# A change to a kernel

A Trainium2 kernel in raw Bass for eight cores. Each change is traced through the code before it is run; then its result is given, and at the end why.

## The inputs

From the reference program:

~~~python
D_MODEL = 1024
BATCH = 8
SEQ = 2048
DEPTH = 1
N_HEADS = 8
HEAD_DIM = 128
ATTN_WIDTH = N_HEADS * HEAD_DIM
CONV_WIDTH = D_MODEL
CONV_K = 3
MOBA_BLOCK = 256
MOBA_TOPK = 3
QUERY_CHUNK = 64
D_FF = 2816
LN_EPS = 1e-5
ALPHA = (2.0 * DEPTH) ** 0.25
BETA = (8.0 * DEPTH) ** -0.25
SPLITS = (ATTN_WIDTH, 2 * ATTN_WIDTH, 3 * ATTN_WIDTH,
          3 * ATTN_WIDTH + CONV_WIDTH, 3 * ATTN_WIDTH + 2 * CONV_WIDTH,
          3 * ATTN_WIDTH + 3 * CONV_WIDTH)
PROJ_COLS = 3 * ATTN_WIDTH + 3 * CONV_WIDTH + 2 * D_MODEL
def setup_inputs(seed: int = 0) -> dict:
    key = jax.random.key(seed)
    ks = jax.random.split(key, 20)
    nrm = jax.random.normal
    L = DEPTH
    x = nrm(ks[0], (BATCH, SEQ, D_MODEL), jnp.float32)
    ffn1_w_up = nrm(ks[1], (L, D_MODEL, 2 * D_FF), jnp.float32) * D_MODEL ** -0.5
    ffn1_w_down = nrm(ks[2], (L, D_FF, D_MODEL), jnp.float32) * (D_FF ** -0.5 * BETA)
    ln1_g = 1.0 + 0.02 * nrm(ks[3], (L, D_MODEL), jnp.float32)
    ln1_b = 0.02 * nrm(ks[4], (L, D_MODEL), jnp.float32)
    col_scale = jnp.ones((PROJ_COLS,), jnp.float32).at[2 * ATTN_WIDTH:3 * ATTN_WIDTH].set(BETA)
    w_in = nrm(ks[5], (L, D_MODEL, PROJ_COLS), jnp.float32) * D_MODEL ** -0.5 * col_scale
    b_gate = 0.1 * nrm(ks[6], (L, 2 * D_MODEL), jnp.float32)
    conv_w = nrm(ks[7], (L, CONV_K, CONV_WIDTH), jnp.float32) * CONV_K ** -0.5
    conv_b = 0.02 * nrm(ks[8], (L, CONV_WIDTH), jnp.float32)
    w_proj_attn = nrm(ks[9], (L, ATTN_WIDTH, D_MODEL), jnp.float32) * ATTN_WIDTH ** -0.5
    w_proj_conv = nrm(ks[10], (L, CONV_WIDTH, D_MODEL), jnp.float32) * CONV_WIDTH ** -0.5
    w_out = nrm(ks[11], (L, D_MODEL, D_MODEL), jnp.float32) * (D_MODEL ** -0.5 * BETA)
    ln2_g = 1.0 + 0.02 * nrm(ks[12], (L, D_MODEL), jnp.float32)
    ln2_b = 0.02 * nrm(ks[13], (L, D_MODEL), jnp.float32)
    ffn2_w_up = nrm(ks[14], (L, D_MODEL, 2 * D_FF), jnp.float32) * D_MODEL ** -0.5
    ffn2_w_down = nrm(ks[15], (L, D_FF, D_MODEL), jnp.float32) * (D_FF ** -0.5 * BETA)
    ln3_g = 1.0 + 0.02 * nrm(ks[16], (L, D_MODEL), jnp.float32)
    ln3_b = 0.02 * nrm(ks[17], (L, D_MODEL), jnp.float32)
    return {"x": x, "ffn1_w_up": ffn1_w_up, "ffn1_w_down": ffn1_w_down,
            "ln1_g": ln1_g, "ln1_b": ln1_b, "w_in": w_in, "b_gate": b_gate,
            "conv_w": conv_w, "conv_b": conv_b, "w_proj_attn": w_proj_attn,
            "w_proj_conv": w_proj_conv, "w_out": w_out, "ln2_g": ln2_g, "ln2_b": ln2_b,
            "ffn2_w_up": ffn2_w_up, "ffn2_w_down": ffn2_w_down,
            "ln3_g": ln3_g, "ln3_b": ln3_b}
~~~

## The kernel

This version passes the check below. Parts that the changes do not touch are left out, as marked.

~~~python
from contextlib import ExitStack
import numpy as np
import concourse.bass as bass
import concourse.mybir as mybir
from concourse.bass_utils import run_bass_kernel_spmd
F32 = mybir.dt.float32
BF16 = mybir.dt.bfloat16
ALU = mybir.AluOpType
AF = mybir.ActivationFunctionType
AX = mybir.AxisListType
D = 1024
S = 2048
T = 512
NT = S // T
DFF = 2816
NJ = DFF // 128
NH = 8
ALPHA = 2.0 ** 0.25
LN_EPS = 1e-5
EPS_S = LN_EPS / (ALPHA * ALPHA)
C_FFN = 0.5 / ALPHA
C_MIX = 1.0 / ALPHA
SCALE = 128 ** -0.5
NSLOT = 7
NEG = -1.0e30
STAGES = ("U1", "D1", "K", "Q", "V", "C", "GP", "W", "U2", "D2")
STAGE_BLOCKS = {"U1": 352, "D1": 176, "K": 64, "Q": 64, "V": 64, "C": 192, "GP": 256, "W": 64, "U2": 352, "D2": 176}
# ... lines 28 to 32 left out
PANELS = _n
GP_ORDER = [("GA", 0, 0), ("GA", 0, 1)]
# ... lines 35 to 38 left out
GP_POS = {k: i for i, k in enumerate(GP_ORDER)}
def blocks_of(unit):
    kind = unit[0]
# ... lines 42 to 48 left out
    if kind in ("K", "Q", "W"):
# ... lines 50 to 55 left out
    if kind in ("GA", "PP"):
# ... lines 57 to 59 left out
def panel_key(unit, i):
    stage, blocks = blocks_of(unit)
    late = unit[0] == "D" and unit[1:3] == (2, 2) and unit[3] >= 8 - HELD
    return stage, unit[1], blocks[i] // 16, late
def pack_weights(inp):
    w_in = inp["w_in"][0]
    out = np.empty((PANELS, 128, 16, 128), np.float32)
    def put(stage, blk, sub):
        out[STAGE_PANEL0[stage] + blk // 16, :, blk % 16, :] = sub
    def group(stage, b0, W, col0, nk):
        for k in range(nk):
            put(stage, b0 + k, W[k * 128:(k + 1) * 128, col0:col0 + 128])
# ... lines 72 to 87 left out
    for c in range(8):
# ... lines 89 to 91 left out
        for u in range(2):
            group("GP", 8 * GP_POS["GA", c, u], w_in, 6144 + 1024 * u + c * 128, 8)
            W = inp["w_proj_attn" if u == 0 else "w_proj_conv"][0]
            group("GP", 8 * GP_POS["PP", c, u], W, c * 128, 8)
    return out.reshape(-1)
def pack_vec(inp):
    def col(v):
        return np.asarray(v, np.float32).reshape(-1, 128).T
    parts = [col(inp["ln1_g"][0]), col(inp["ln1_b"][0]), col(inp["ln2_g"][0]), col(inp["ln2_b"][0]),
             col(inp["ln3_g"][0]), col(inp["ln3_b"][0]), col(inp["b_gate"][0]),
             col(inp["conv_w"][0][0]), col(inp["conv_w"][0][1]), col(inp["conv_w"][0][2]),
             col(inp["conv_b"][0])]
    return np.ascontiguousarray(np.concatenate(parts, axis=1))
NV = 96
V_LN = [(0, 8), (16, 24), (32, 40)]
V_BG = 48
V_CW = (64, 72, 80)
V_CB = 88
NCST = 256 + 64
# ... lines 111 to 124 left out
def tanh_form(t, w, j):
    return (t, w) not in ((0, 1), (3, 2)) and ((t, w) != (1, 1) or j >= 8)
def bare(t, li):
    return t == 3 and li > 0
def rows_of(t):
    return [(h, s) for h in range(NH) for s in range(4)]
def row_chunks(t, s):
    return 4 * t + s + 1
def row_pieces(t, s):
    n = 128 * row_chunks(t, s)
    return [(k, min(512, n - k)) for k in range(0, n, 512)]
def row_exps(t, s):
    n = 128 * row_chunks(t, s)
    if t < 2:
        return [(0, n, 0, 0)]
    last = 512 * (len(row_pieces(t, s)) - 1)
    return [(k, min(256, n - k), k // 256, 0 if k < last else 1) for k in range(0, n, 256)]
def exp_of(t, s, p):
    return max(i for i, (k, n, _, _) in enumerate(row_exps(t, s)) if k < 512 * p + 512)
def score_parts(t, s):
    n = len(row_pieces(t, s))
    return (range(0, n), range(0)) if n <= 2 else (range(0, n - 1), range(n - 1, n))
def together(t):
    return (4, 4, 2, 1)[t]
def turned_at(t, h, s):
    if t == 0:
        return 2048 * (h % 2), 512, 128 * s
    if t == 3:
        return 2048 * (s % 2), 128, 0
    w = 128 * together(t)
    return 0, w, 128 * (s % together(t))
def turns_of(t, s):
    n = row_chunks(t, s)
    return [range(c, min(c + 8, n)) for c in range(0, n, 8)]
def stage_ffn(t, w):
    out = [("U", t, w, j, u) for j in range(NJ) for u in range(2)]
    return out + [("D", t, w, n, part) for n in range(8) for part in range(2)]
def with_norm(units, t, li, at, step, rows=True):
    pieces = {at: [("LM", t, li)], at + 1: [("LR", t, li)]}
    for c in range(8):
        pieces.setdefault(at + 2 + c * step, []).append(("LX", t, li, c))
        if rows:
            pieces[at + 2 + c * step].append(("LF", t, li, c))
    out = []
    for i, x in enumerate(units):
        out += pieces.pop(i, []) + [x]
    for i in sorted(pieces):
        out += pieces[i]
    return out
HELD = 4
def mixed(convs, ups):
    out = []
    convs, ups = list(convs), list(ups)
    step = max(1, len(ups) // max(1, len(convs)))
    while convs or ups:
        out += convs[:1] + ups[:step]
        convs, ups = convs[1:], ups[step:]
    return out
def fill_of(t):
    convs = [("C", t, c, p) for c in range(8) for p in range(3)]
    def ups(tt, w, j0=0):
        return [("U", tt, w, j, u) for j in range(j0, NJ) for u in range(2)]
    def downs(tt, w, n0=0, n1=8):
        return [("D", tt, w, n, part) for n in range(n0, n1) for part in range(2)]
    if t == 0:
        return mixed(convs[:8], ups(1, 1, 8)) + mixed(convs[8:], downs(1, 1))
    if t == 3:
        return mixed(convs, ups(2, 2)) + downs(2, 2, 0, 8 - HELD)
    out = mixed(convs[:12], ups(t - 1, 2)) + downs(t - 1, 2)
    return out + with_norm(mixed(convs[12:], ups(t + 1, 1)), t - 1, 2, 2, 4) + downs(t + 1, 1)
def stage_rows(t):
    rows = rows_of(t)
    fill = fill_of(t)
    weight = [11 if u[0] == "D" else 0 if u[0][0] == "L" else 8 for u in fill]
    total = sum(weight)
    done = 0
    out = []
    def turned(p, half):
        if half and len(turns_of(t, p[2])) == 1:
            return []
        return [("T",) + p + (half,), (("TD",) if half == 0 else ("TA",)) + p]
    def product(p):
        if t == 3:
            return [("PV",) + p, ("DV",) + p]
        g = together(t)
        return [("PV",) + p, ("AO", t, p[1], p[2] // g)] if p[2] % g == g - 1 else []
    def back(p):
        if t < 3:
            return []
        return [("OT",) + p] + ([("AO", t, p[1], p[2] // 2)] if p[2] % 2 == 1 else [])
    def scaled(p):
        return [("SC",) + p] if t < 3 else []
    p = pp = None
    for r, (h, s) in enumerate(rows):
        mine = []
        while fill and (done < total * (r + 1) / len(rows) or fill[0][0][0] == "L"):
            done += weight.pop(0)
            mine.append(fill.pop(0))
        row = (t, h, s)
        n = len(mine)
        cuts = (n + 2) // 3, (2 * n + 2) // 3
        if t in (0, 3) and any(u[0] == "D" for u in mine):
            cuts = 0, 1 if t == 0 else 2
        A, B, C = mine[:cuts[0]], mine[cuts[0]:cuts[1]], mine[cuts[1]:]
        out += [("S",) + row + (0,), ("S",) + row + (1,), ("RM",) + row + (0,), ("RM",) + row + (1,)]
        if t == 3:
            out += A + (turned(p, 0) if p else []) + (product(pp) if pp else []) + [("EX",) + row + (0,), ("EX",) + row + (1,)]
            out += [("E" if kept_back(u) else "EV",) + u for u in A] + B + (turned(p, 1) if p else []) + (back(pp) if pp else []) + C
            pp, p = p, row
            continue
        out += A + (product(pp) if pp else []) + [("EX",) + row + (0,), ("EX",) + row + (1,)]
        out += turned(p, 0) if p else []
        out += (scaled(row) if t == 0 else []) + B + (back(pp) if pp else [])
        out += turned(p, 1) if p else []
        out += (scaled(row) if t > 0 else []) + C
        pp, p = p, row
    last = [product(pp) + turned(p, 0), back(pp) + turned(p, 1), product(p), back(p)]
    return out + fill, last
def kept_back(u):
    return u[0] == "D" or (u[0] == "C" and u[3] == 1)
def plan():
    out = stage_ffn(0, 1)
    out += with_norm([("U", 1, 1, j, u) for j in range(8) for u in range(2)], 0, 0, 3, 1, False)
    for t in range(NT):
        kqv = [("K", t, h) for h in range(NH)] + [("Q", t, h) for h in range(NH)]
        kqv += [("V", t, i, sp) for i in range(4) for sp in range(2)]
        if t >= 2:
            kqv.append(("GS", t))
        if t > 0:
            kqv = with_norm(kqv, t - 1, 1, 3, 2)
        else:
            for c in range(8):
                kqv.insert(9 + 2 * c, ("LF", 0, 0, c))
        out += kqv
        rows, last = stage_rows(t)
        out += [("X", t)] + rows + [("X", None)]
        gp = [(k, t, c, u) for (k, c, u) in GP_ORDER]
        tail = []
        for x in last:
            tail += x + [gp.pop(0)]
        if t < 3:
            gp = with_norm(gp, t + 1, 0, 0, 2)
        out += tail + gp
        if t == 3:
            out += [("PL",)]
        out += [("W", t, n) for n in range(8)]
    held = [("D", 2, 2, n, part) for n in range(8 - HELD, 8) for part in range(2)]
    out += with_norm(held, 3, 1, 2, 0, False) + [("E",) + u for u in held]
    units = stage_ffn(3, 2)
    last = []
    for i, x in enumerate(units):
        last += [x] + ([("LF", 3, 1, (i - 3) // 2)] if 3 <= i < 19 and i % 2 else []) + ([("PL",)] if i == 2 * NJ - 1 else [])
    out += with_norm(last, 2, 2, 32, 2)
    out += [("LM", 3, 2), ("LR", 3, 2)] + [(k, 3, 2, c) for c in range(8) for k in ("LX", "LF")]
    return out
PLAN = plan()
TAKEN = {x[1:] for x in PLAN if x[0] == "E"}
TAKEN_V = {x[1:] for x in PLAN if x[0] in ("E", "EV")}
PANEL_FEED = []
PANEL_NO = {}
PANEL_END = {}
for _u in PLAN:
    _stage, _blocks = blocks_of(_u)
    for _i in range(len(_blocks)):
        _key = panel_key(_u, _i)
        if _key not in PANEL_NO:
            PANEL_NO[_key] = len(PANEL_FEED)
            PANEL_FEED.append(_key)
        PANEL_END[PANEL_NO[_key]] = (_u, _i)
class Signals:
    def __init__(self, nc, es, names, table):
        self.handle = {k: es.enter_context(nc.semaphore(k)) for k in names}
        self.count = dict.fromkeys(names, 0)
        self.known = table
        self.values = {}
    def sig(self, name, *key):
        self.count[name] += 1
        self.values[(name,) + key] = self.count[name]
        return self.handle[name], 1
    def landed(self, name, *key):
        self.count[name] += 16
        self.values[(name,) + key] = self.count[name]
        return self.handle[name], 16
    def at(self, name, *key):
        if self.known is None:
            return self.handle[name], 1
        return self.handle[name], self.known[(name,) + key]
SIGNALS = ["mm", "silu", "gh", "hid", "resid", "sq", "acc", "lnd", "xc", "msq", "rstd", "xhat", "xbn", "xfn", "kt", "ks", "km", "qv",
           "vva", "vvd", "gsel", "bmax", "negm", "bias", "expp", "psc", "ta", "td", "rec", "dv", "ao", "cvh", "halo_in", "ub",
           "halo_out", "tapa", "tap", "co", "sga", "gy", "mrg", "setup", "cons", "lntab", "xca", "xcd", "xfl", "vecl", "identl", "tril", "pastl"] + \
          ["xbl%d" % t for t in range(1, NT)] + ["xq%d" % c for c in range(8)] + ["slot%d" % i for i in range(NSLOT)] + \
          ["spw%d" % c for c in range(8)] + ["rl%d" % c for c in range(8)] + ["st%d" % c for c in range(8)]
def build_program(table):
    nc = bass.Bass("TRN2", target_bir_lowering=False)
    xT = nc.dram_tensor("xT", [D, S], F32, kind="ExternalInput").ap()
    wpk = nc.dram_tensor("wpk", [PANELS * 128 * 2048], F32, kind="ExternalInput").ap()
    vecd = nc.dram_tensor("vec", [128, NV], F32, kind="ExternalInput").ap()
    cstd = nc.dram_tensor("cst", [128, NCST], F32, kind="ExternalInput").ap()
    outT = nc.dram_tensor("outT", [D, S], F32, kind="ExternalOutput").ap()
    spill = [nc.dram_tensor("spill%d" % t, [8, 128, T], F32).ap() for t in range(NT)]
    xTv = xT.rearrange("(c p) s -> p c s", p=128)
    oTv = outT.rearrange("(c p) s -> p c s", p=128)
    with ExitStack() as es:
        def sb(name, shape, dt):
            return es.enter_context(nc.sbuf_tensor(name, shape, dt))
        G = Signals(nc, es, SIGNALS, table)
        sig, at, landed = G.sig, G.at, G.landed
        KT = sb("KT", [128, NH * S], BF16)
        VV = sb("VV", [128, S // 128, NH, 130], BF16)
        xf = sb("xf", [128, 8 * T], F32)
        xb = [sb("xb%d" % i, [128, 8, T], BF16) for i in range(2)]
        hF = sb("hF", [128, 24, T], BF16)
        qa = sb("qa", [128, NH, T], BF16)
        co = sb("co", [128, 8, T], BF16)
        ring = [sb("ring%d" % i, [128, 2048], BF16) for i in range(NSLOT)]
        P = [sb("P%d" % i, [128, S], BF16) for i in range(2)]
        PT = sb("PT", [128, 4096], BF16)
# ... lines 342 to 355 left out
        epst = sb("epst", [128, 2], F32)
# ... lines 357 to 367 left out
        scr = es.enter_context(nc.psum_tensor("scr", [128, 4 * T], F32))
        pbk = [scr[:, i * T:(i + 1) * T] for i in range(4)] + [es.enter_context(nc.psum_tensor("pb%d" % i, [128, T], F32)) for i in range(4, 8)]
# ... lines 370 to 374 left out
        def pt(t, h, s, c, n=1):
            o, w, q = turned_at(t, h, s)
            return PT[:, o + c * w:o + (c + n) * w].rearrange("p (c q) -> p c q", q=w)[:, :, q:q + 128]
        prod = pbk[5][:, 0:129]
        def scores_at(t, h, s, k0, n):
            o = T * ((4 * h + s) % 2) if t == 0 else 0
            return scr[:, o + k0:o + k0 + n]
        def kt(h):
            return KT[:, h * S:(h + 1) * S]
        def xfc(t, li, c):
            base = xf3 if t == 3 and li > 0 else xf
            return base[:, c * T:(c + 1) * T]
        def back(t, c):
            return xf3[:, c * T:(c + 1) * T] if t == 3 else hF[:, 8 + 2 * c:10 + 2 * c, :].rearrange("p a s -> p (a s)").bitcast(F32)
        def accs(t, li):
            if t == 3 and li > 0:
                return late[:, 0:T], late[:, T:2 * T]
            return acc1[:, :], acc2[:, :]
        def merged(t, c):
            return hF[:, c, :] if t < 3 else xb[0][:, c, :]
        def sq(n):
            return tb[2 + n % 2]
        def stat_after(src):
            kind, t, w = src
            return (t, 1) if kind == "W" else (t, 0 if w == 1 else 2)
        bank_of = {}
        freed_by = {}
        def take_bank(key, b, *freed):
            before = freed_by.get(b, ())
            freed_by[b] = freed
            bank_of[key] = b
            return b, before
        panel_freed = {}
        @block.tensor
        def _(e):
            banks = {"n": 0, "all": [0, 1, 2, 3, 6, 7]}
            def any_bank(key, *freed):
                b = banks["all"][banks["n"] % len(banks["all"])]
                banks["n"] += 1
                return take_bank(key, b, *freed)
            def open_bank(before):
                for f in before:
                    e.wait_ge(*at(*f))
            here = {"panel": -1}
            def weight(unit, i):
                blk = blocks_of(unit)[1][i]
                gi = PANEL_NO[panel_key(unit, i)]
                if gi == 0 and unit == ("U", 0, 1, 0, 0):
                    if i == 0:
                        e.wait_ge(*at("slot0", 0, "front"))
                elif here["panel"] != gi:
                    e.wait_ge(*at("slot%d" % (gi % NSLOT), gi))
                    here["panel"] = gi
                return gi, ring[gi % NSLOT], (blk % 16) * 128
            def group(unit, b, rhs, first=None, opens=True, closes=True):
                _, blocks = blocks_of(unit)
                last = len(blocks) - 1
                for i in range(len(blocks)):
                    gi, w, c0 = weight(unit, i)
                    if first:
                        first(i)
                    ins = e.matmul(pbk[b][:, :], lhsT=w[:, c0:c0 + 128], rhs=rhs(i), start=(opens and i == 0), stop=(closes and i == last),
                                   skip_group_check=not (opens and closes))
                    if i == last:
                        ins.then_inc(*sig("mm", *unit))
                    if PANEL_END[gi] == (unit, i):
                        if i < last:
                            ins.then_inc(*sig("mm", "panel", gi))
                            panel_freed[gi] = ("mm", "panel", gi)
                        else:
                            panel_freed[gi] = ("mm",) + unit
            def up(t, w, j, u):
# ... lines 447 to 454 left out
                if j == 0 and u == 0:
                    if w == 1 and t == 0:
                        def first(k):
                            e.wait_ge(*at("xca" if k % 2 == 0 else "xcd", k))
                    elif w == 1:
                        e.wait_ge(*at("xbl%d" % t))
                    else:
                        def first(k):
                            e.wait_ge(*at("xbn", t, 1, k))
                group(unit, b, lambda k: xb[t % 2][:, k, :], first)
            def down(t, w, n, part):
                unit = ("D", t, w, n, part)
# ... lines 467 to 469 left out
                else:
                    b = bank_of[unit] = bank_of["D", t, w, n, 0]
                def first(k):
                    if n == 0 and part == 1 and k >= 8:
                        e.wait_ge(*at("hid", t, w, 11 + k))
                if n == 0:
                    e.wait_ge(*at("hid", t, w, 10 + 8 * part))
                group(unit, b, lambda k: hF[:, 11 * part + k, :], first, part == 0, part == 1)
            def norm_sums(t, li):
                a1, a2 = accs(t, li)
                for m, a in enumerate((a1, a2)):
                    b, before = any_bank(("LM", t, li, m), (("xc", t, li, 7) if bare(t, li) else ("lnd", t, li, "nmr")) if m == 0 else ("lnd", t, li, "var"))
                    open_bank(before)
                    e.wait_ge(*at("acc", t, li, 7, m))
                    e.matmul(pbk[b][:, :], lhsT=onesf[:], rhs=a, start=True, stop=True).then_inc(*sig("mm", "LM", t, li, m))
            def keys(t, h):
                unit = ("K", t, h)
                b, before = any_bank(unit, ("kt", t, h), ("ks", t, h))
                open_bank(before)
                def first(k):
                    if h == 0:
                        e.wait_ge(*at("xbn", t, 0, k))
                group(unit, b, lambda k: xb[t % 2][:, k, :], first)
            def queries(t, h):
                unit = ("Q", t, h)
                b, before = any_bank(unit, ("qv", t, h))
                open_bank(before)
                group(unit, b, lambda k: xb[t % 2][:, k, :])
# ... lines 498 to 511 left out
            def gate_scores(t):
                b, before = any_bank(("GS", t), ("gsel", t, "Gm"))
                open_bank(before)
                e.wait_ge(*at("qv", t, NH - 1))
                e.wait_ge(*at("km", t))
                ins = None
                for sub in range(4):
                    for h in range(NH):
                        j = sub * 8 + h
                        ins = e.matmul(pbk[b][:, j * 8:(j + 1) * 8], lhsT=qa[:, h, sub * 128:(sub + 1) * 128],
                                       rhs=kmT[:, h, :], start=True, stop=True)
                ins.then_inc(*sig("mm", "GS", t))
            def scores(t, h, s, half):
                if (h, s, half) == (0, 0, 0):
                    e.wait_ge(*at("qv", t, NH - 1))
                    e.wait_ge(*at("kt", t, NH - 1))
                    if t == 0:
                        e.wait_ge(*at("identl"))
                        e.wait_ge(*at("tril"))
                pieces = row_pieces(t, s)
                q = qa[:, h, s * 128:(s + 1) * 128]
# ... lines 533 to 557 left out
            def weighted(t, h, s):
                r = 4 * h + s
                g = together(t)
                if (t, r) == (3, 0):
                    e.wait_ge(*at("setup", "vones"))
                if r == g - 1:
                    e.wait_ge(*at("vva", t, 3))
# ... lines 565 to 584 left out
            def turn_back(t, h, s):
                e.wait_ge(*at("dv", t, h, s))
                e.transpose(pback[:, (s % 2) * 128:(s % 2) * 128 + 128], ob[s % 2][:], identb[:]).then_inc(*sig("mm", "OT", t, h, s))
            def conv(t, c, p):
                unit = ("C", t, c, p)
                b, before = any_bank(unit, (("cvh", t, c), ("ub", t, c), ("co", t, c))[p])
                open_bank(before)
                group(unit, b, lambda k: xb[t % 2][:, k, :])
            def gate(t, c, u):
                unit = ("GA", t, c, u)
                b, before = any_bank(unit, ("sga", t, c, u))
                open_bank(before)
                group(unit, b, lambda k: xb[t % 2][:, k, :])
            def project(t, c, u):
                unit = ("PP", t, c, u)
                b, before = any_bank(unit, ("gy", t, c, u))
                open_bank(before)
                def first(k):
                    if c == 0:
                        e.wait_ge(*(at("ao", t, k, 0 if t < 2 else 1) if u == 0 else at("co", t, k)))
                group(unit, b, lambda k: (qa if u == 0 else co)[:, k, :], first)
            def out_proj(t, n):
                unit = ("W", t, n)
                b, before = any_bank(unit, ("resid", "W", t, 0, n))
                open_bank(before)
                def first(k):
                    if n == 0:
                        e.wait_ge(*at("mrg", t, k))
                group(unit, b, lambda k: merged(t, k), first)
            e.wait_ge(*at("setup", "ones"))
            for x in PLAN:
                kind = x[0]
                if kind == "U":
                    up(*x[1:])
                elif kind == "D":
                    down(*x[1:])
                elif kind == "LM":
                    norm_sums(*x[1:])
                elif kind == "K":
                    keys(*x[1:])
                elif kind == "Q":
                    queries(*x[1:])
                elif kind == "V":
                    values(*x[1:])
                elif kind == "GS":
                    gate_scores(*x[1:])
                elif kind == "X":
# ... lines 632 to 649 left out
        def _(e):
            free = {}
            def wait_free(buf):
                if buf in free:
                    e.wait_ge(*at(*free[buf]))
            def up_gate(t, w, j):
                i = j % 2
                e.wait_ge(*at("mm", "U", t, w, j, 0))
                wait_free(("tb", i))
                free["tb", i] = ("hid", t, w, j)
                pb = pbk[bank_of["U", t, w, j, 0]]
                if tanh_form(t, w, j):
                    e.activation(out=tb[i][:], in_=pb[:, :], func=AF.Tanh, scale=0.5).then_inc(*sig("silu", t, w, j))
                else:
                    e.activation(out=tb[i][:], in_=pb[:, :], func=AF.Silu).then_inc(*sig("silu", t, w, j))
            def square(kind, t, w, n):
                _, li = stat_after((kind, t, w))
                e.wait_ge(*at("resid", kind, t, w, n))
                wait_free(("tb", 2 + n % 2))
                free["tb", 2 + n % 2] = ("acc", t, li, max(1, n), 1)
                e.activation(out=sq(n)[:], in_=xfc(t, li, n), func=AF.Square).then_inc(*sig("sq", t, li, n))
            def norm_scale(t, li):
                a1, a2 = accs(t, li)
                e.wait_ge(*at("mm", "LM", t, li, 0))
                e.activation(out=a1, in_=pbk[bank_of["LM", t, li, 0]][:, :], func=AF.Square).then_inc(*sig("msq", t, li))
                e.wait_ge(*at("lnd", t, li, "var"))
                e.activation(out=a2, in_=a2, func=AF.Ln, bias=epst[:, 0:1], scale=1.0).then_inc(*sig("rstd", t, li, 0))
                e.wait_ge(*at("rstd", t, li, 0))
                e.activation(out=a2, in_=a2, func=AF.Exp, scale=-0.5).then_inc(*sig("rstd", t, li, 1))
            def norm_out(t, li, c):
                g0, b0 = V_LN[li]
                x = xfc(t, li, c)
                e.wait_ge(*at("xhat", t, li, c, 1))
                e.activation(out=xb[t % 2][:, c, :], in_=x, func=AF.Identity, bias=vec[:, b0 + c:b0 + c + 1],
                             scale=vec[:, g0 + c:g0 + c + 1]).then_inc(*sig("xbn", t, li, c))
            def norm_rows(t, li, c):
                g0, b0 = V_LN[li]
                x = xfc(t, li, c)
                e.wait_ge(*at("xhat", t, li, c, 1))
                if li < 2:
                    e.wait_ge(*at("xbn", t, li, c))
                e.activation(out=x, in_=x, func=AF.Identity, bias=vec[:, b0 + c:b0 + c + 1],
                             scale=vec[:, g0 + c:g0 + c + 1]).then_inc(*sig("xfn", t, li, c))
            def keys(t, h):
                e.wait_ge(*at("mm", "K", t, h))
                e.copy(out=kt(h)[:, t * T:(t + 1) * T], in_=pbk[bank_of["K", t, h]][:, :]).then_inc(*sig("kt", t, h))
            def values(t, i):
                e.wait_ge(*at("mm", "V", t, i, 0))
                e.copy(out=VV[:, 4 * t:4 * t + 2, 2 * i:2 * i + 2, 0:128],
                       in_=pbk[bank_of["V", t, i, 0]][:, :].rearrange("p (a h b) -> p a h b", a=2, h=2)).then_inc(*sig("vva", t, i))
            def exps(t, h, s, half):
# ... lines 701 to 703 left out
                if r >= 2 and half == 0:
                    ph, ps = rows[r - 2]
                    e.wait_ge(*at("mm", "T", t, ph, ps, len(turns_of(t, ps)) - 1))
                for i, (k0, n, blk, part) in enumerate(row_exps(t, s)):
                    if part == half:
# ... lines 709 to 715 left out
            def turn(t, h, s):
                n = len(turns_of(t, s)[1])
                e.wait_ge(*at("mm", "T", t, h, s, 1))
                e.copy(out=pt(t, h, s, 8, n), in_=pturn[:, 0:n * 128].rearrange("p (c q) -> p c q", q=128)).then_inc(*sig("ta", t, h, s))
            def turned_back(t, h, j):
                if t < 3:
                    g = together(t)
                    e.wait_ge(*at("mm", "PV", t, h, g * j + g - 1))
                    e.copy(out=qa[:, h, 128 * g * j:128 * g * (j + 1)], in_=pbk[5][:, 0:128 * g]).then_inc(*sig("ao", t, h, j))
                    return
                e.wait_ge(*at("mm", "OT", t, h, 2 * j + 1))
                e.copy(out=qa[:, h, j * 256:(j + 1) * 256], in_=pback[:, :]).then_inc(*sig("ao", t, h, j))
            def conv(t, c, p):
# ... lines 729 to 734 left out
                elif p == 1:
                    wait_free(("ub", c % 2))
                    free["ub", c % 2] = ("tap", t, c, 0)
                    if t > 0:
                        e.wait_ge(*at("halo_out", t - 1, c))
                    else:
                        e.wait_ge(*at("setup", "halo"))
                    e.copy(out=u[:, 0:2], in_=uhalo[:, c, :]).then_inc(*sig("halo_in", t, c))
                    e.wait_ge(*at("ub", t, c))
                    wait_free("sa")
                    free["sa"] = ("co", t, c)
                    e.activation(out=sa[:], in_=u[:, 2:T + 2], func=AF.Identity, bias=vec[:, V_CB + c:V_CB + c + 1],
                                 scale=vec[:, V_CW[2] + c:V_CW[2] + c + 1]).then_inc(*sig("tapa", t, c))
                    e.wait_ge(*at("halo_in", t, c))
                    e.copy(out=uhalo[:, c, :], in_=u[:, T:T + 2]).then_inc(*sig("halo_out", t, c))
            def gate(t, c, u):
                i = (2 * c + u) % 4
                e.wait_ge(*at("mm", "GA", t, c, u))
                wait_free(("tb", i))
                free["tb", i] = ("mrg", t, c)
                e.activation(out=tb[i][:], in_=pbk[bank_of["GA", t, c, u]][:, :], func=AF.Tanh,
                             bias=hb[:, 8 * u + c:8 * u + c + 1], scale=0.5).then_inc(*sig("sga", t, c, u))
            for c in range(0, 8, 2):
                e.wait_ge(*at("xq%d" % c))
                e.copy(out=xb[0][:, c, :], in_=xf[:, c * T:(c + 1) * T]).then_inc(*sig("xca", c))
            e.wait_ge(*at("vecl"))
            e.wait_ge(*at("setup", "eps"))
            e.wait_ge(*at("cons", "hb"))
            for x in PLAN:
                if x in TAKEN:
                    continue
                if x[0] == "E":
                    x = x[1:]
                kind = x[0]
                if kind == "U" and x[4] == 0:
                    up_gate(*x[1:4])
                elif kind == "D" and x[4] == 1:
                    square("D", x[1], x[2], x[3])
                elif kind == "W":
                    square("W", x[1], 0, x[2])
                elif kind == "PL":
                    e.activation(out=epst[:, 1:2], in_=epst[:, 0:1], func=AF.Ln).then_inc(*sig("lntab"))
                elif kind == "LM":
                    norm_scale(*x[1:])
                elif kind == "LX" and x[2] < 2:
                    norm_out(*x[1:])
                elif kind == "LF":
                    norm_rows(*x[1:])
                elif kind == "K":
                    keys(*x[1:])
                elif kind == "V" and x[3] == 0:
                    values(*x[1:3])
                elif kind == "EX":
# ... lines 788 to 797 left out
        def _(e):
# ... lines 799 to 814 left out
            def add_square(t, li, n):
                _, a2 = accs(t, li)
                if n == 0:
                    return
                e.wait_ge(*at("sq", t, li, n))
                if n == 1:
                    e.tensor_tensor(out=a2, in0=sq(0)[:], in1=sq(1)[:], op=ALU.add).then_inc(*sig("acc", t, li, 1, 1))
                else:
                    e.wait_ge(*at("acc", t, li, n - 1, 1))
                    e.tensor_tensor(out=a2, in0=a2, in1=sq(n)[:], op=ALU.add).then_inc(*sig("acc", t, li, n, 1))
            def resid(kind, t, w, n):
# ... lines 826 to 835 left out
                else:
                    key, coef = ("D", t, w, n, 1), (0.5 * C_FFN if tanh_form(t, w, NJ - 1) else C_FFN)
                    e.wait_ge(*at("mm", *key))
                    e.wait_ge(*((at("xfl", t) if t > 0 else at("xq%d" % n)) if w == 1 else at("xfn", t, 1, n)))
                e.scalar_tensor_tensor(out=x, in0=pbk[bank_of[key]][:, :], scalar=coef, in1=old, op0=ALU.mult,
                                       op1=ALU.add).then_inc(*sig("resid", kind, t, w, n))
# ... lines 842 to 852 left out
            def centre(t, li, c):
                x = xfc(t, li, c)
                e.tensor_tensor(out=x, in0=x, in1=pbk[bank_of["LM", t, li, 0]][:, :], op=ALU.subtract).then_inc(*sig("xc", t, li, c))
            def norm_stats(t, li):
                a1, a2 = accs(t, li)
                e.wait_ge(*at("msq", t, li))
                if bare(t, li):
                    e.wait_ge(*at("mm", "LM", t, li, 0))
                    centre(t, li, 0)
                    centre(t, li, 1)
                e.wait_ge(*at("mm", "LM", t, li, 1))
                e.tensor_tensor(out=a2, in0=pbk[bank_of["LM", t, li, 1]][:, :], in1=a1,
                                op=ALU.subtract).then_inc(*sig("lnd", t, li, "var"))
# ... lines 866 to 868 left out
            def norm_shift(t, li):
                if bare(t, li):
                    return
                a1, a2 = accs(t, li)
                e.wait_ge(*at("rstd", t, li, 1))
                e.scalar_tensor_tensor(out=a1, in0=pbk[bank_of["LM", t, li, 0]][:, :], scalar=-1.0, in1=a2, op0=ALU.mult,
                                       op1=ALU.mult).then_inc(*sig("lnd", t, li, "nmr"))
# ... lines 876 to 891 left out
            def keys(t, h):
                e.wait_ge(*at("kt", t, h))
                e.tensor_reduce(out=ksum[:, h, 2 * t:2 * t + 2],
                                in_=pbk[bank_of["K", t, h]][:, :].rearrange("p (a b) -> p a b", a=2),
                                axis=AX.X, op=ALU.add).then_inc(*sig("ks", t, h))
            def key_means(t):
                e.wait_ge(*at("ks", t, NH - 1))
                if t == 0:
                    e.wait_ge(*at("setup", "km"))
                e.tensor_scalar(out=kmT[:, :, 2 * t:2 * t + 2], in0=ksum[:, :, 2 * t:2 * t + 2], scalar1=1.0 / 256.0,
                                scalar2=None, op0=ALU.mult).then_inc(*sig("km", t))
            def queries(t, h):
                e.wait_ge(*at("mm", "Q", t, h))
                e.tensor_scalar(out=qa[:, h, :], in0=pbk[bank_of["Q", t, h]][:, :], scalar1=SCALE, scalar2=None,
                                op0=ALU.mult).then_inc(*sig("qv", t, h))
            def values(t, i):
                e.wait_ge(*at("mm", "V", t, i, 1))
                e.tensor_copy(out=VV[:, 4 * t + 2:4 * t + 4, 2 * i:2 * i + 2, 0:128],
                              in_=pbk[bank_of["V", t, i, 1]][:, :].rearrange("p (a h b) -> p a h b", a=2, h=2)).then_inc(*sig("vvd", t, i))
            def select(t):
                e.wait_ge(*at("mm", "GS", t))
                if t == 2:
                    e.wait_ge(*at("pastl"))
                e.tensor_tensor(out=Gm[:].rearrange("p (a h b) -> p a h b", h=8, b=8),
                                in0=pbk[bank_of["GS", t]][:, 0:256].rearrange("p (a h b) -> p a h b", h=8, b=8),
# ... lines 917 to 927 left out
            def row_max(t, h, s, half):
# ... lines 929 to 931 left out
                if t < 2:
                    if half == 0:
                        e.wait_ge(*at("mm", "S", t, h, s, last))
                        e.tensor_reduce(out=negm[i][:, 0:1], in_=scores_at(t, h, s, 0, keys), axis=AX.X, op=ALU.max,
                                        negate=True).then_inc(*sig("bias", t, h, s))
                    return
                nb = len(row_exps(t, s))
                if half == 0:
                    e.wait_ge(*at("mm", "S", t, h, s, last - 1))
                    e.tensor_reduce(out=bm[i][:, 0:2 * last], in_=scores_at(t, h, s, 0, 512 * last).rearrange("p (a b) -> p a b", b=256),
                                    axis=AX.X, op=ALU.max).then_inc(*sig("bmax", t, h, s, 0))
                    return
                e.wait_ge(*at("mm", "S", t, h, s, last))
                k0 = 512 * last
                full = (keys - k0) // 256
# ... lines 947 to 964 left out
            def turn(t, h, s):
                n = len(turns_of(t, s)[0])
                e.wait_ge(*at("mm", "T", t, h, s, 0))
                e.tensor_copy(out=pt(t, h, s, 0, n), in_=pturn[:, 0:n * 128].rearrange("p (c q) -> p c q", q=128)).then_inc(*sig("td", t, h, s))
            def row_scale(t, h, s):
# ... lines 970 to 973 left out
                if n > 1:
                    e.tensor_reduce(out=den[i][:, 7:8], in_=den[i][:, 0:n], axis=AX.X, op=ALU.add).then_inc(*sig("rec", t, h, s, "sum"))
                    e.wait_ge(*at("rec", t, h, s, "sum"))
                    total = den[i][:, 7:8]
                e.reciprocal(out=rden[i][:], in_=total).then_inc(*sig("rec", t, h, s))
                e.wait_ge(*at("rec", t, h, s))
                w = 128 * row_chunks(t, s)
                e.tensor_scalar(out=P[i][:, 0:w], in0=P[i][:, 0:w], scalar1=rden[i][:, 0:1], scalar2=None,
                                op0=ALU.mult).then_inc(*sig("psc", t, h, s))
            def divide(t, h, s):
                e.wait_ge(*at("mm", "PV", t, h, s))
                e.reciprocal(out=rden[s % 2][:], in_=prod[:, 128:129]).then_inc(*sig("rec", t, h, s))
                e.wait_ge(*at("rec", t, h, s))
                e.tensor_scalar(out=ob[s % 2][:], in0=prod[:, 0:128], scalar1=rden[s % 2][:, 0:1], scalar2=None,
                                op0=ALU.mult).then_inc(*sig("dv", t, h, s))
            def conv(t, c, p):
                u = ub[c % 2]
                if p == 1:
# ... lines 992 to 994 left out
                    if pt >= 0:
                        e.wait_ge(*at("halo_out", pt, pc))
                    e.tensor_tensor(out=u[:, 2:T + 2], in0=sh[:], in1=pbk[bank_of["C", t, c, 1]][:, :],
                                    op=ALU.mult).then_inc(*sig("ub", t, c))
                elif p == 2:
                    e.wait_ge(*at("tapa", t, c))
                    e.scalar_tensor_tensor(out=sa[:], in0=u[:, 1:T + 1], scalar=vec[:, V_CW[1] + c:V_CW[1] + c + 1],
                                           in1=sa[:], op0=ALU.mult, op1=ALU.add).then_inc(*sig("tap", t, c, 1))
                    e.wait_ge(*at("tap", t, c, 1))
                    e.scalar_tensor_tensor(out=sa[:], in0=u[:, 0:T], scalar=vec[:, V_CW[0] + c:V_CW[0] + c + 1],
                                           in1=sa[:], op0=ALU.mult, op1=ALU.add).then_inc(*sig("tap", t, c, 0))
                    e.wait_ge(*at("mm", "C", t, c, 2))
                    e.wait_ge(*at("tap", t, c, 0))
                    e.tensor_tensor(out=co[:, c, :], in0=sa[:], in1=pbk[bank_of["C", t, c, 2]][:, :],
                                    op=ALU.mult).then_inc(*sig("co", t, c))
            def project(t, c, u):
                g = tb[(2 * c + u) % 4]
                e.wait_ge(*at("mm", "PP", t, c, u))
                e.wait_ge(*at("sga", t, c, u))
                e.scalar_tensor_tensor(out=g[:], in0=g[:], scalar=1.0, in1=pbk[bank_of["PP", t, c, u]][:, :], op0=ALU.add,
                                       op1=ALU.mult).then_inc(*sig("gy", t, c, u))
                if u == 1:
                    e.wait_ge(*at("gy", t, c, 1))
                    e.tensor_tensor(out=merged(t, c), in0=tb[(2 * c) % 4][:], in1=g[:], op=ALU.add).then_inc(*sig("mrg", t, c))
            for c in range(1, 8, 2):
                e.wait_ge(*at("xq%d" % c))
                e.tensor_copy(out=xb[0][:, c, :], in_=xf[:, c * T:(c + 1) * T]).then_inc(*sig("xcd", c))
            e.wait_ge(*at("vecl"))
            e.tensor_scalar(out=hb[:], in0=vec[:, V_BG:V_BG + 16], scalar1=0.5, scalar2=None, op0=ALU.mult).then_inc(*sig("cons", "hb"))
            for x in PLAN:
                if x in TAKEN_V:
# ... lines 1026 to 1064 left out
        def _(e):
            def feed(gi):
                stage, t, p, late = PANEL_FEED[gi]
                slot = gi % NSLOT
                if gi >= NSLOT:
                    e.wait_ge(*at(*panel_freed[gi - NSLOT]))
                n = (STAGE_PANEL0[stage] + p) * 128 * 2048
                src = wpk[n:n + 128 * 2048].rearrange("(p f) -> p f", p=128)
                e.dma_start(out=ring[slot][:], in_=src).then_inc(*landed("slot%d" % slot, gi))
            def load_xb(t):
                if t >= 2:
                    e.wait_ge(*at("mm", "U", t - 2, 2, NJ - 1, 1))
                e.dma_start(out=xb[t % 2][:], in_=xTv[:, :, t * T:(t + 1) * T]).then_inc(*landed("xbl%d" % t))
            first = wpk[0:128 * 2048].rearrange("(p f) -> p f", p=128)
            e.dma_start(out=ring[0][:, 0:1024], in_=first[:, 0:1024]).then_inc(*landed("slot0", 0, "front"))
            e.wait_ge(*at("slot0", 0, "front"))
            e.dma_start(out=ring[0][:, 1024:2048], in_=first[:, 1024:2048]).then_inc(*landed("slot0", 0))
            e.memset(onesf[:], 1.0 / D).then_inc(*sig("setup", "ones"))
            e.memset(epst[:], EPS_S).then_inc(*sig("setup", "eps"))
            e.memset(uhalo[:], 0.0).then_inc(*sig("setup", "halo"))
            e.memset(kmT[:], 0.0).then_inc(*sig("setup", "km"))
            e.memset(VV[:, :, :, 128:130], 1.0).then_inc(*sig("setup", "vones"))
            for gi in range(1, NSLOT):
                feed(gi)
            e.dma_start(out=identb[:], in_=cstd[:, 0:128]).then_inc(*landed("identl"))
            e.dma_start(out=trineg[:], in_=cstd[:, 128:256]).then_inc(*landed("tril"))
            for gi in range(NSLOT, len(PANEL_FEED)):
                feed(gi)
                if PANEL_FEED[gi] == ("U1", 0, 14, False):
# ... lines 1094 to 1098 left out
        def _(e):
            def norm_row(t, c):
                return xfc(t, 0, c)
            def store_row(t, c):
                e.wait_ge(*at("xfn", t, 2, c))
                e.dma_start(out=oTv[:, c, t * T:(t + 1) * T], in_=xfc(t, 2, c)).then_inc(*landed("st%d" % c, t))
            def load_x(t):
                e.dma_start(out=xf[:].rearrange("p (c s) -> p c s", c=8), in_=xTv[:, :, t * T:(t + 1) * T]).then_inc(*landed("xfl", t))
            def spill_out(t):
                for c in range(8):
                    e.wait_ge(*at("xfn", t, 0, c))
                    e.dma_start(out=spill[t][c], in_=norm_row(t, c)).then_inc(*landed("spw%d" % c, t))
            def spill_in(t):
                for c in range(8):
                    e.wait_ge(*at("spw%d" % c, t))
                    e.dma_start(out=back(t, c), in_=spill[t][c]).then_inc(*landed("rl%d" % c, t))
            for c in range(8):
                e.dma_start(out=xf[:, c * T:(c + 1) * T], in_=xTv[:, c, 0:T]).then_inc(*landed("xq%d" % c))
            e.dma_start(out=vec[:], in_=vecd).then_inc(*landed("vecl"))
            e.dma_start(out=past[:].rearrange("p a b c -> p (a b c)"), in_=cstd[:, 256:320]).then_inc(*landed("pastl"))
            spill_out(0)
            for c in range(8):
                e.wait_ge(*at("spw%d" % c, 0))
            load_x(1)
            for t in range(1, NT):
                e.wait_ge(*at("mm", "D", t, 1, 7, 1))
                spill_in(t - 1)
                spill_out(t)
                if t + 1 < NT:
# ... lines 1128 to 1132 left out
            h, s = rows_of(3)[-1]
            e.wait_ge(*at("mm", "S", 3, h, s, len(row_pieces(3, s)) - 1))
            spill_in(3)
            for t in (2, 3):
# ... lines 1137 to 1141 left out
def build_nc():
    _, table = build_program(None)
    nc, again = build_program(table)
    assert again == table
    return nc
_CACHE = {}
def kernel(**inputs):
    x = np.asarray(inputs["x"], np.float32)
    B = x.shape[0]
# ... lines 1151 to 1163 left out
~~~

## The check

Each version is built for the chip and then run in the instruction-level simulator with its race detector on. The run must end, and the outputs must be finite and agree with the reference within bounds. A version can fail by a data race, a semaphore race, a deadlock, NaN or inf, wrong values, a read of memory that it has not written, or a refusal by the build. The simulator fills memory that was never written with NaN and refuses most reads of bytes that still belong to an earlier tile.

## Change 1, to the kernel above

~~~diff
--- before.py
+++ after.py
@@ -160,7 +160,7 @@
     out = [("U", t, w, j, u) for j in range(NJ) for u in range(2)]
     return out + [("D", t, w, n, part) for n in range(8) for part in range(2)]
 def with_norm(units, t, li, at, step, rows=True):
-    pieces = {at: [("LM", t, li)], at + 1: [("LR", t, li)]}
+    pieces = {at: [("LM", t, li)], at + 1: [("LR", t, li)] + [("PT",)] * (t < 3 and (t, li) != (2, 2))}
     for c in range(8):
         pieces.setdefault(at + 2 + c * step, []).append(("LX", t, li, c))
         if rows:
@@ -195,7 +195,7 @@
 def stage_rows(t):
     rows = rows_of(t)
     fill = fill_of(t)
-    weight = [11 if u[0] == "D" else 0 if u[0][0] == "L" else 8 for u in fill]
+    weight = [11 if u[0] == "D" else 0 if u[0][0] == "L" or u[0] == "PT" else 8 for u in fill]
     total = sum(weight)
     done = 0
     out = []
@@ -217,7 +217,7 @@
     p = pp = None
     for r, (h, s) in enumerate(rows):
         mine = []
-        while fill and (done < total * (r + 1) / len(rows) or fill[0][0][0] == "L"):
+        while fill and (done < total * (r + 1) / len(rows) or fill[0][0][0] == "L" or fill[0][0] == "PT"):
             done += weight.pop(0)
             mine.append(fill.pop(0))
         row = (t, h, s)
@@ -249,7 +249,7 @@
         kqv = [("K", t, h) for h in range(NH)] + [("Q", t, h) for h in range(NH)]
         kqv += [("V", t, i, sp) for i in range(4) for sp in range(2)]
         if t >= 2:
-            kqv.append(("GS", t))
+            kqv.insert(2 * NH + 2, ("GS", t))
         if t > 0:
             kqv = with_norm(kqv, t - 1, 1, 3, 2)
         else:
@@ -480,6 +480,8 @@
                 for m, a in enumerate((a1, a2)):
                     b, before = any_bank(("LM", t, li, m), (("xc", t, li, 7) if bare(t, li) else ("lnd", t, li, "nmr")) if m == 0 else ("lnd", t, li, "var"))
                     open_bank(before)
+                    if (t, li, m) == (0, 0, 0):
+                        e.wait_ge(*at("setup", "ones"))
                     e.wait_ge(*at("acc", t, li, 7, m))
                     e.matmul(pbk[b][:, :], lhsT=onesf[:], rhs=a, start=True, stop=True).then_inc(*sig("mm", "LM", t, li, m))
             def keys(t, h):
@@ -611,7 +613,6 @@
                     if n == 0:
                         e.wait_ge(*at("mrg", t, k))
                 group(unit, b, lambda k: merged(t, k), first)
-            e.wait_ge(*at("setup", "ones"))
             for x in PLAN:
                 kind = x[0]
                 if kind == "U":
@@ -754,6 +755,8 @@
                 free["tb", i] = ("mrg", t, c)
                 e.activation(out=tb[i][:], in_=pbk[bank_of["GA", t, c, u]][:, :], func=AF.Tanh,
                              bias=hb[:, 8 * u + c:8 * u + c + 1], scale=0.5).then_inc(*sig("sga", t, c, u))
+            for c in range(1, 8, 2):
+                e.dma_start(out=xf[:, c * T:(c + 1) * T], in_=xTv[:, c, 0:T]).then_inc(*landed("xq%d" % c))
             for c in range(0, 8, 2):
                 e.wait_ge(*at("xq%d" % c))
                 e.copy(out=xb[0][:, c, :], in_=xf[:, c * T:(c + 1) * T]).then_inc(*sig("xca", c))
@@ -772,6 +775,8 @@
                     square("D", x[1], x[2], x[3])
                 elif kind == "W":
                     square("W", x[1], 0, x[2])
+                elif kind == "PT":
+                    e.activation(out=epst[:, 1:2], in_=epst[:, 0:1], func=AF.Tanh).then_inc(*sig("lntab"))
                 elif kind == "PL":
                     e.activation(out=epst[:, 1:2], in_=epst[:, 0:1], func=AF.Ln).then_inc(*sig("lntab"))
                 elif kind == "LM":
@@ -1077,7 +1082,6 @@
                 e.dma_start(out=xb[t % 2][:], in_=xTv[:, :, t * T:(t + 1) * T]).then_inc(*landed("xbl%d" % t))
             first = wpk[0:128 * 2048].rearrange("(p f) -> p f", p=128)
             e.dma_start(out=ring[0][:, 0:1024], in_=first[:, 0:1024]).then_inc(*landed("slot0", 0, "front"))
-            e.wait_ge(*at("slot0", 0, "front"))
             e.dma_start(out=ring[0][:, 1024:2048], in_=first[:, 1024:2048]).then_inc(*landed("slot0", 0))
             e.memset(onesf[:], 1.0 / D).then_inc(*sig("setup", "ones"))
             e.memset(epst[:], EPS_S).then_inc(*sig("setup", "eps"))
@@ -1112,7 +1116,7 @@
                 for c in range(8):
                     e.wait_ge(*at("spw%d" % c, t))
                     e.dma_start(out=back(t, c), in_=spill[t][c]).then_inc(*landed("rl%d" % c, t))
-            for c in range(8):
+            for c in range(0, 8, 2):
                 e.dma_start(out=xf[:, c * T:(c + 1) * T], in_=xTv[:, c, 0:T]).then_inc(*landed("xq%d" % c))
             e.dma_start(out=vec[:], in_=vecd).then_inc(*landed("vecl"))
             e.dma_start(out=past[:].rearrange("p a b c -> p (a b c)"), in_=cstd[:, 256:320]).then_inc(*landed("pastl"))
~~~

### Trace

1. Hunks in order.
 - `with_norm`: a `("PT",)` follows `LR` when t < 3 and (t, li) is not (2, 2).
 - `stage_rows`: PT gets weight 0, and the `while` also pulls PT.
 - `plan`: `GS` moves from the end of `kqv` to index 2·8+2 = 18.
 - `norm_sums`: a wait on `setup`/"ones" is added for (0, 0, 0), and the same wait is removed ahead of the tensor loop.
 - Scalar prologue: DMAs for odd chunks of `xf`, on `xq1, 3, 5, 7`.
 - Scalar loop: PT runs Tanh from `epst[:, 0:1]` to `epst[:, 1:2]` and increments `lntab`.
 - GpSimd: the wait on `slot0` between the two DMAs into `ring[0]` is removed.
 - Last queue: `range(8)` becomes `range(0, 8, 2)` for `xq`.

2. PT in the plan. Does a one-element tuple break any walk? `PANEL_FEED` calls `blocks_of` on every unit. That function is partly left out, but `("PL",)` already goes through it with the same length. In `stage_rows`, `u[0][0]` of PT is "P", and both edited tests name PT explicitly. `kept_back(("PT",))` would test `u[0]` against "D" and then "C", both false, so `u[3]` is never indexed. It is only used at t = 3 anyway, whose fill has no `with_norm`. In the fills for t = 1 and 2, PT appears once, with li = 2 and t − 1 = 0 or 1. PT increases `n` in one row by 1, so `cuts` may move one unit between A, B and C. The tensor, scalar and vector engines walk the same `PLAN`, so the move is common to them. In the printed tensor branches no kind equals "PT". The remaining tensor and vector branches are left out.

3. PT's instruction. Input `epst[:, 0:1]` and output `epst[:, 1:2]` are [128, 1] fp32 in SBUF, legal for ScalarE. Who writes column 0 first? `e.memset(epst[:], EPS_S)` on GpSimd, and `e.wait_ge(*at("setup", "eps"))` stands before the scalar loop. Column 1 is written by PT and PL on this engine only. `norm_scale` reads column 0 as bias, and no one writes that column again. The Skill says an ACTIVATE of a function from another set costs a table load, which is what PT brings forward; it changes no values. `lntab` has no printed waiter, and one engine does all its increments.

4. GS at index 18. For t = 2, `kqv` holds K 0–7, Q 8–15, V(0,0) 16, V(0,1) 17, GS 18. `with_norm(kqv, t - 1, 1, 3, 2)` inserts LM at 3, LR and PT at 4, and LX at 5, 7, ..., 19. So LX c = 7 now comes just after GS. Can GS be blocked? It waits on `qv` for h = 7 (vector, at Q 15) and `km` for t, which follows `ks` for h = 7. Both come from vector work for units earlier in the plan. Its bank is the one taken six `any_bank` calls earlier: V01, V00, Q7, Q6, Q5, Q4. So the freeing signal is `qv` for h = 4, also earlier. The vector `select` waits on `mm` GS, which needs nothing later than itself. The six takes after GS are the V units (1,0) to (3,1), and the next take opens GS's bank on `gsel` "Gm", produced by `select`. No cycle appears. `kmT` columns for t + 1 are written by the vector engine after its `select(t)` waited on `mm` GS, so the read is ordered before that write. Part of `select` is left out.

5. The removed "ones" wait on the tensor queue. What did it cover? Only `onesf` is written before that increment. The printed reader of `onesf` is the `norm_sums` matmul, and the first `norm_sums` in the plan is LM (0, 0), after `stage_ffn(0, 1)`. There the wait precedes the m = 0 matmul, and later matmuls follow in program order. `identb` has its own `identl`, and `vones` its own wait. Closed.

6. Odd `xq` DMAs on the scalar queue. Writers: scalar for c = 1, 3, 5, 7, the last queue for c = 0, 2, 4, 6, so each semaphore still has exactly one 16-count increment. Destinations are disjoint column ranges of `xf`. Readers: vector copies wait on `xq1` and so on, scalar copies on `xq0` and so on, and `resid` waits on `xq%d` for n. `load_x(1)`, which rewrites `xf`, is issued after the waits on `spw0` to `spw7`, and those spills follow `xfn`, which follows `resid`. The chain holds. DMAs issued from ACT are ordinary HWDGE plain copies.

7. The `slot0` hunk. The lines now read:
 `e.dma_start(out=ring[0][:, 0:1024], ...).then_inc(*landed("slot0", 0, "front"))`
 `e.dma_start(out=ring[0][:, 1024:2048], ...).then_inc(*landed("slot0", 0))`.
`landed` adds 16 each time, so "front" is value 16 and gi = 0 is value 32, both on the same handle `slot0`. Nothing stands between the issues, so both DMAs are in flight together.

8. Who waits on 16? In `weight`, for gi = 0 and unit `("U", 0, 1, 0, 0)` at i = 0: `e.wait_ge(*at("slot0", 0, "front"))`, i.e. `slot0 >= 16`. Each U unit has 8 blocks (352 = 22·2·8), so this unit reads blocks 0–7, columns 0–1023 of `ring[0]`. Unit (0, 1, 0, 1) has blocks 8–15. `here["panel"]` is still −1, so it waits for 32, which is sound for both halves.

9. Can 16 be reached without the first half landing? The two DMAs total 32 increments, and any 16 of them satisfy the wait. The Trainium skill, on DMA, says a DMA's increment comes from up to 16 engines finishing independently. It also says that when two DMAs in flight share one semaphore, the later one's early completions can fill the count before the earlier has landed; one semaphore per in-flight slot is its rule. It further states that two DMAs through the same engine are not ordered by that. So ten +1s of the front and six of the back can meet the wait. Then the matmul reads `ring[0][:, 0:1024]` while part of it is still being written.

10. Does anything else order it? Previously the GpSimd wait at 16 kept the second DMA unissued until the first had reached its full count, so 16 could only be the first DMA's. No other line does that: `setup` "ones" no longer stands before the first matmul either, and in any case it follows only the issue of the DMAs. `xca` for k = 0 concerns `xf` and `xb`. The suspicion stands. Later uses of `slot0` (gi = 7, 14, ...) wait on `panel_freed` first, so they are not affected.

11. Weighing. PT, GS, the "ones" move and the split `xq` loads close on their lines as printed. The `slot0` wait at 16 can be met by increments of two different DMAs, at the very first matmul. The forecast is a semaphore race. The unordered read of `ring[0]` is its consequence, and comes second as a data race; finite outputs may even be right on a kind schedule, but the detector looks at possible orders.

Verdict before the run: it fails with a semaphore race (chance of passing: 9 in 100).

### Result

The version failed with a semaphore race.

~~~text
SemaphoreRace: PE (I-46) waits for semaphore $162 slot0 >= 16, which can be met by Pool (I-19732) (incremented it to 16) and also by Pool (I-19733) (incremented it to 32): on hardware the wait may pass after either.
~~~

## Trying a fix

Steps 7 to 10 found this fault. PE (I-46) is the `slot0 >= 16` wait in `weight`; Pool (I-19732) and Pool (I-19733) are the two half loads of `ring[0]`, counted to 16 and 32. The removed Pool wait set it off; the front half needs a semaphore of its own.

~~~diff
--- before.py
+++ after.py
@@ -314,5 +314,5 @@
            "halo_out", "tapa", "tap", "co", "sga", "gy", "mrg", "setup", "cons", "lntab", "xca", "xcd", "xfl", "vecl", "identl", "tril", "pastl"] + \
           ["xbl%d" % t for t in range(1, NT)] + ["xq%d" % c for c in range(8)] + ["slot%d" % i for i in range(NSLOT)] + \
-          ["spw%d" % c for c in range(8)] + ["rl%d" % c for c in range(8)] + ["st%d" % c for c in range(8)]
+          ["spw%d" % c for c in range(8)] + ["rl%d" % c for c in range(8)] + ["st%d" % c for c in range(8)] + ["front"]
 def build_program(table):
     nc = bass.Bass("TRN2", target_bir_lowering=False)
@@ -422,5 +422,5 @@
                 if gi == 0 and unit == ("U", 0, 1, 0, 0):
                     if i == 0:
-                        e.wait_ge(*at("slot0", 0, "front"))
+                        e.wait_ge(*at("front"))
                 elif here["panel"] != gi:
                     e.wait_ge(*at("slot%d" % (gi % NSLOT), gi))
@@ -1082,5 +1082,5 @@
                 e.dma_start(out=xb[t % 2][:], in_=xTv[:, :, t * T:(t + 1) * T]).then_inc(*landed("xbl%d" % t))
             first = wpk[0:128 * 2048].rearrange("(p f) -> p f", p=128)
-            e.dma_start(out=ring[0][:, 0:1024], in_=first[:, 0:1024]).then_inc(*landed("slot0", 0, "front"))
+            e.dma_start(out=ring[0][:, 0:1024], in_=first[:, 0:1024]).then_inc(*landed("front"))
             e.dma_start(out=ring[0][:, 1024:2048], in_=first[:, 1024:2048]).then_inc(*landed("slot0", 0))
             e.memset(onesf[:], 1.0 / D).then_inc(*sig("setup", "ones"))
~~~

`front >= 16` now counts only columns 0 to 1023, and `slot0 >= 16` only the rest. The next unit inherits the first wait through PE order, and the load of panel 7 follows `panel_freed[0]`, hence both. The semaphore list grows from 93 to 94, and with `slot0` at $162 the last becomes $193, under 256. What remains is a second fault that the early stop hid, most likely around the moved `GS` or `PT` in left-out lines. Chance of passing: 88 in 100.

The patched version passed the check.

The run confirms the patch and the forecast; the patched version was not run on a chip. The patch cures the fault: 16 on `front` can come only from the first half load. It adds no further order, and both loads may still be in flight together, so nothing of the change is given up. The forecast's $193 assumes that semaphores are numbered in list order. `PT`, the moved `GS`, the "ones" wait and the split `xq` loads passed together, none alone.

## Why change 1 failed

The rule that decides is the Trainium skill's, on DMA: the 16 counts of a DMA come from engines that finish independently, so while two DMAs on one semaphore are in flight, a wait for the first one's 16 does not show that the first has landed. That wait needs a semaphore of its own, or an order that holds the second DMA's counts back. Before the change, the Pool wait kept the second DMA unissued until the first had its full count, so 16 could mean only the front half.

A chip is at risk too: the skill reports stale data seen on trn2 when two DMAs in flight shared a semaphore. For this kernel that is not run.

The trace in hindsight. The forecast was right, by the real cause. Steps 7 to 10 decided it.

Step 4 has one false count: "the next take opens GS's bank". With six banks in rotation the sixth take after GS reuses its bank, so V(3,1) itself opens it, if each V unit takes one bank. Its wait on `gsel` "Gm" still needs nothing later, so no cycle follows.

Step 3's "Column 1 is written by PT and PL on this engine only" is false: `e.memset(epst[:], EPS_S)` on GpSimd writes both columns. The scalar wait on `setup`/"eps" orders that write first, so no fault follows.

Step 5's "Only `onesf` is written before that increment" leaves out that in the old kernel the Pool wait also put the landing of the front half of `ring[0]` before it. The tensor queue's own wait on `slot0` was meant to cover that half, so moving the "ones" wait brings no fault of its own.

Step 4's V bank order and step 8's "blocks 0–7" rest on left-out lines.

The data race ranked second in step 11 is not reported for the patched version, where `front` orders that read. The patched version keeps PT, GS at index 18, the moved "ones" wait and the split `xq` loads as the change wrote them. Its pass bears out that they bring no fault which this check reports, left-out branches included, though it tests them only together.

To carry over. When a change removes a wait between two DMAs that increment one semaphore, check every wait on an intermediate count: once both are in flight, that count no longer identifies the first DMA. Give the DMA that is waited for alone its own semaphore, or keep the other's increments ordered after the first's or after the wait. A wait for the full total of both still holds.
